# A change to a kernel

A Trainium2 kernel in Tile. Each change is traced through the code before it is run; then its result is given, and at the end why.

## The inputs

From the reference program:

~~~python
D_MODEL = 1024
BATCH = 1
SEQ = 512
DEPTH = 2
MLA_HEADS = 8
MLA_NOPE = 64
MLA_ROPE = 32
MLA_V = 64
Q_LORA = 384
KV_LORA = 256
MLA_WIDTH = MLA_HEADS * MLA_V
DIL_PAIRS = ((128, 1), (512, 4), (2048, 16))
DIL_GROUPS = 3
DIL_HEADS = 8
DIL_HD = 64
DIL_WIDTH = DIL_HEADS * DIL_HD
ROT_DIM = DIL_HD // 4
MIX_WIDTH = MLA_WIDTH + DIL_WIDTH
ROPE_THETA = 500000.0
Q_BLOCK = 128
EPS = 1e-6
IN_SPLITS = (Q_LORA, KV_LORA, MLA_ROPE, MLA_WIDTH, 3 * DIL_GROUPS * DIL_WIDTH, DIL_WIDTH)
IN_WIDTH = Q_LORA + KV_LORA + MLA_ROPE + MLA_WIDTH + 3 * DIL_GROUPS * DIL_WIDTH + DIL_WIDTH
GRID_W = 64
CTX_LEN = 256
N_Q_HEADS = 8
N_KV_HEADS = 2
HEAD_DIM = 64
Q_PER_KV = N_Q_HEADS // N_KV_HEADS
ATTN_WIDTH = N_Q_HEADS * HEAD_DIM
KV_WIDTH = N_KV_HEADS * HEAD_DIM
ROPE_THETA_2 = 10000.0
POOL_WINDOWS = (2, 4, 8, 16)
POOL_GROUP = 128
POOL_WIDTH = POOL_GROUP * len(POOL_WINDOWS)
SG_GROUPS = 4
SG_GROUP_WIDTH = 128
SG_CHUNK = 128
SG_WIDTH = SG_GROUPS * SG_GROUP_WIDTH
CONV_K = 3
def setup_inputs(seed=0):
    out = dict(first_inputs(seed))
    for name, value in second_inputs(seed + 1).items():
        if name != "x":
            out[name + "_2"] = value
    return out
def setup_inputs(seed=0):
    import zlib
    import numpy as np
    out = dict(_drawn_inputs(seed))
    spreads = {}
    factors = {'norm_g': 8.0,
     'q_norm_g': 8.0,
     'kv_norm_g': 8.0,
     'ctx_2': 5.451,
     'q_gain_2': 8.0,
     'k_gain_2': 8.0,
     'sg_gain_2': 4.651,
     'router_g_b_2': 20.897,
     'router_e_b_2': 22.484,
     'sg_b_2': 3.356}
    for name, (base, spread) in spreads.items():
        noise = np.random.default_rng([zlib.crc32(name.encode()), seed]).standard_normal(out[name].shape)
        drawn = base * np.exp(spread * noise) if base else spread * noise
        out[name] = __import__('jax').numpy.asarray(drawn.astype(out[name].dtype))
    for name, factor in factors.items():
        out[name] = (out[name] * factor).astype(out[name].dtype)
    return out
~~~

## The kernel

This version passes the check below. Parts that the changes do not touch are left out, as marked.

~~~python
import ml_dtypes
import numpy as np
import concourse.bass as bass
import concourse.tile as tile
from concourse import mybir
F32 = mybir.dt.float32
F32R = mybir.dt.float32r
BF16 = mybir.dt.bfloat16
I32 = mybir.dt.int32
U32 = mybir.dt.uint32
AF = mybir.ActivationFunctionType
ALU = mybir.AluOpType
AX = mybir.AxisListType
PSUM = bass.MemoryType.PSUM
DRAM = bass.MemoryType.DRAM
TAGS = {}
P = 128
S = 512
D = 1024
EPS = 1e-6
BIG = 1e30
DIL_SCALE = 64 ** -0.5
# ... lines 23 to 44 left out
    for L in range(2):
# ... lines 46 to 93 left out
        for L in range(2)
# ... lines 95 to 135 left out
    for L in range(2):
# ... lines 137 to 144 left out
def constants():
# ... lines 146 to 151 left out
    cd, sd = tables(S, 16, 500000.0)
    cl = np.arange(S).reshape(P, 4).T.reshape(-1)
# ... lines 154 to 158 left out
    cm, sm = tables(S, 32, 500000.0)
# ... lines 160 to 169 left out
    for r in range(4):
# ... lines 171 to 173 left out
        ok = (np.abs(key - (P * i + t)[:, None]) <= 64) & (key >= 0) & (key < S)
# ... lines 175 to 178 left out
    rows = S // 64
    half = 32
    inv2 = (np.float32(10000.0) ** (-np.arange(0, half, 2, dtype=np.float32) / np.float32(half))).astype(np.float32)
    row = np.repeat(np.arange(rows, dtype=np.float32), 64)
    colp = np.tile(np.arange(64, dtype=np.float32), rows)
    ang = np.stack([row[:, None] * inv2, colp[:, None] * inv2], axis=1)
# ... lines 185 to 187 left out
    tt = np.arange(S)
    ic = []
    for w in (2, 4, 8, 16):
        ic.append(1.0 / (np.clip(tt + w - w // 2, 0, S) - np.clip(tt - w // 2, 0, S)))
# ... lines 192 to 195 left out
    info = np.zeros((P, 4, 16, 3), np.float32)
    info[..., 0] = np.arange(P)[:, None, None]
    info[..., 1] = (P * np.arange(4) - 4096)[None, :, None]
    c["info"] = info.astype(bf)
    c["iota"] = np.tile(np.arange(P), (P, 1)).astype(bf)
    c["dil_mask"] = m.astype(bf)
    return c
LATE = ("v4", "sB", "gk", "ss8", "ss", *(f"rs_{c}{n}" for c in "vyhu" for n in "1n"))
# ... lines 204 to 228 left out
class K:
    def __init__(self, tc, ins, sb, ps, dr):
        self.tc, self.nc, self.I, self.sb, self.ps, self.dr = tc, tc.nc, ins, sb, ps, dr
# ... lines 232 to 235 left out
        self.of = {}
        self.mod = {}
        self.v4 = ("v4", 10)
        self.n = 0
        self.flip = 0
    def nm(self, s):
        self.n += 1
        return f"{s}_{self.n}"
    def t(self, shape, tag, bufs, dt=F32):
        pool = self.sb if tag in ("wraw", "whi", "wlo", "cath", "catl") else self.two if tag == "big" else self.of.get(tag, self.pool)
        if TAGS is not None:
            n = int(np.prod(shape[1:])) * (2 if dt == BF16 else 4)
            key = (pool.name, tag)
            TAGS[key] = max(TAGS.get(key, 0), n * bufs)
        return pool.tile(shape, dt, tag=tag, bufs=bufs, name=self.nm(tag))
    def phase(self, name, *groups):
        return Phase(self, name, groups)
    def const(self, key, shape, dt=F32, src=None):
        tl = self.sb.tile(shape, dt, tag="c_" + key, bufs=1, name="c_" + key)
        self.nc.sync.dma_start(tl, self.I[key] if src is None else src)
        return tl
    def arrive(self, halves=2):
        for _ in range(halves):
            if self.tail is not None:
# ... lines 260 to 270 left out
    def bank(self, tag, dt=F32):
        bufs = {"mm": 3, "s": 2, "pt": 2, "av": 1}[tag]
        return self.ps.tile([P, 512], dt, tag=tag, bufs=bufs, name=self.nm("ps" + tag))
# ... lines 274 to 277 left out
    def weights(self, src, off, n, gate=None, raw=None, sub=None, tag=None):
        nc = self.nc
        if raw is None:
            raw = self.raw(src, off, n)
        if gate is not None:
            m = gate.shape[-1]
            r3 = raw.rearrange("p (a b) -> p a b", b=m)
            nc.gpsimd.tensor_tensor(r3, r3, gate.unsqueeze(1).to_broadcast([P, n // m, m]), ALU.mult)
        hi = self.t([P, n], *(tag or ("whi", 3)), F32R)
        lo = self.t([P, n], *(tag or ("wlo", 3)), F32R)
        self.split_to(hi, lo, raw, sub)
        if self.extra is not None:
            next(self.extra, None)
        return hi, lo
    def mm3(self, out, lhs, rhs, first, last):
        mm = self.nc.tensor.matmul
        mm(out, lhs[0], rhs[0], start=first, stop=False)
        mm(out, lhs[0], rhs[1], start=False, stop=False)
        mm(out, lhs[1], rhs[0], start=False, stop=last)
    def fm(self, w, nk, rhs):
        acc = self.bank("mm")
        for c in range(nk):
            wc = (w[0][:, c * P : (c + 1) * P], w[1][:, c * P : (c + 1) * P])
            self.mm3(acc, wc, rhs[c], c == 0, c == nk - 1)
        return acc
    def copy(self, out, in_):
        self.flip ^= 1
        if self.flip:
            self.nc.scalar.activation(out, in_, AF.Copy)
        else:
            self.nc.vector.tensor_copy(out, in_)
    def rsqrt(self, ss, n, eps=True):
# ... lines 310 to 317 left out
        v.tensor_scalar(y.bitcast(I32), x.bitcast(I32), -0.5, float(0x5F3759DF), op0=ALU.mult, op1=ALU.add)
        v.tensor_scalar(h, x, -0.5, None, op0=ALU.mult)
        for _ in range(3):
# ... lines 321 to 327 left out
    def split_to(self, hi, lo, src, sub=None):
        self.nc.scalar.activation(hi, src, AF.Copy)
        (sub or self.nc.vector).tensor_tensor(lo, src, hi.bitcast(F32), ALU.subtract)
    def transpose_norm(self, xn, hT, i):
        nc = self.nc
        for q in range(2):
            pt = self.bank("pt")
# ... lines 335 to 339 left out
            ks = slice(4 * q, 4 * q + 4)
            self.split_to(hT[0][:, ks, c0 : c0 + P], hT[1][:, ks, c0 : c0 + P], src)
def run(g):
    for _ in g:
        pass
def weave(units, fill):
    total, done, j = sum(c for c, _ in fill), 0.0, 0
# ... lines 347 to 352 left out
def block1_layer(k, L, x, hT):
    nc, I, t, fm = k.nc, k.I, k.t, k.fm
    ident = k.ident
    if L:
        gB = t([P, D], "v4", 10)
# ... lines 358 to 362 left out
    def wc_weights(half):
        return [
            k.weights(I["wc"][L], half * 2688 + k0_ * 336, nk * 336, raw=raws[k0_ // 3] if half == 0 else None,
                      tag=("v4", 10) if half == 0 and k0_ < 6 else None)
            for k0_, nk in chunks
        ]
    def latents(half, i):
        acc = k.bank("mm")
        for c in range(8):
            w = wc[half][c // 3]
            o = (c % 3) * 336
            k.mm3(acc[:, 0:336], tok(c, slice(i * P, (i + 1) * P)),
                  (w[0][:, o : o + 336], w[1][:, o : o + 336]), c == 0, c == 7)
        k.copy(cts[i][:, half * 336 : (half + 1) * 336], acc[:, 0:336])
    wc = [wc_weights(0)] if L else []
    ctp = [t([P, 2, 672], "PT", 2) for _ in range(2)]
# ... lines 379 to 396 left out
    def qk(hp):
        out = qks[hp] = {}
        tiles = []
        R = []
        def block(b):
# ... lines 402 to 404 left out
            acc = fm(k.weights(I["wqk"][L], (hp * 6 + b) * 1024, 1024), 8, hfm)
            if (tt, g) == (1, 0):
# ... lines 407 to 410 left out
                nc.scalar.activation(body, acc, AF.Copy)
            else:
                dst = body = t([P, 512], "qk", 10)
                nc.scalar.activation(
                    dst.rearrange("p (r l) -> p r l", r=4),
                    acc.rearrange("p (l r) -> p r l", r=4),
                    AF.Copy,
                    scale=-DIL_SCALE if tt == 0 else 1.0,
# ... lines 419 to 424 left out
        def rope():
            dil_cs = t([P, 2, 512], "v4", 10)
            nc.sync.dma_start(dil_cs, I["dil_cs"])
            for j in range(2):
# ... lines 429 to 434 left out
                else:
                    for sl, perm in ((slice(0, 32), "p (r l) -> p r l"), (slice(32, 64), "p (r l) -> p l r")):
# ... lines 437 to 443 left out
    def vproj(half):
        vs = vss[half] = {}
        ws = {}
        def tile(g, i):
            if i == 0:
                base = (half * 3 + g) * 2048
                ws[g] = [k.weights(I["wv"][L], base + c * 1024, 1024) for c in range(2)]
                vs[g] = t([P, 4, 256], "v4", 10)
            acc = k.bank("mm")
            sl = slice(i, 512, 4) if g else slice(i * P, (i + 1) * P)
            for c in range(8):
                w, o = ws[g][c // 4], (c % 4) * 256
                k.mm3(acc[:, 0:256], tok(c, sl), (w[0][:, o : o + 256], w[1][:, o : o + 256]), c == 0, c == 7)
            if g:
                nc.scalar.activation(vs[g][:, i, :], acc[:, 0:256], AF.Copy, scale=0.5)
            else:
                for src, dst in ((0, 64), (64, 0)):
                    nc.scalar.activation(vs[g][dst : dst + 64, (i + (src > 0)) % 4, :], acc[src : src + 64, 0:256], AF.Copy, scale=0.5)
        return [(2.6, lambda g=g, i=i: tile(g, i)) for g in (1, 2, 0) for i in range(4)]
    def gate(which, hp):
        def step():
            acc = fm(k.weights(I["wg"][L], (which * 4 + hp) * 1024, 1024), 8, hfm)
            sg = gates[(which, hp)] = t([P, 512], "gc", 2)
            nc.scalar.activation(sg, acc, AF.Tanh, scale=0.5)
            nc.vector.scalar_tensor_tensor(sg, sg, 1.0, acc, op0=ALU.add, op1=ALU.mult)
        return [(5.1, step)]
    def wout(grp, ws=None):
        ws = ws or []
        def tile(i):
            if not ws:
                ws.extend(k.weights(I["wo"][L], grp * 2048 + n * 1024, 1024) for n in range(2))
            cat = cats[grp]
            for n in range(2):
                acc = k.bank("mm")
                for b in range(2):
                    cs = slice(i * P, (i + 1) * P)
                    w = ws[n]
                    k.mm3(acc, (cat[0][:, b, cs], cat[1][:, b, cs]),
                          (w[0][:, b * 512 : (b + 1) * 512], w[1][:, b * 512 : (b + 1) * 512]), b == 0, b == 1)
                xs = x[:, i, n * 512 : (n + 1) * 512]
                nc.vector.tensor_tensor(xs, acc, xs, ALU.add)
        return [(2.6, lambda i=i: tile(i)) for i in range(4)]
    def proj(hp):
        w = []
        def query():
            w.append(k.weights(I["wm"][L], 1792 + hp * 640, 640))
            qa = fm(w[0], 3, cT[0:3])
            for e in range(2):
                h = 2 * hp + e
                q = t([96, 512], "qk", 10)
                nc.scalar.activation(q[0:64, :], qa[e * 64 : e * 64 + 64, :], AF.Copy, scale=-MLA_SCALE)
# ... lines 495 to 505 left out
    def steps(fill):
        for _, s in fill:
# ... lines 508 to 514 left out
    for i in range(4):
        junk = t([P, 512], "pr", 3)
        nc.scalar.activation(junk[:, 0:384], cts[i][:, 0:384], AF.Square, scale=float(384 ** -0.5), accum_out=ss[:, i : i + 1])
        nc.scalar.activation(junk[:, 0:256], cts[i][:, 384:640], AF.Square, scale=float(256 ** -0.5), accum_out=ss[:, 4 + i : 5 + i])
# ... lines 519 to 528 left out
    def latent(b):
        pt = k.bank("pt")
        for i in range(4):
            nc.tensor.transpose(pt[:, i * P : (i + 1) * P], cts[i][:, b * P : (b + 1) * P], ident)
        c_ = t([P, 2, 512], "v4", 10, F32R)
        nc.scalar.activation(c_[:, 0, :], pt, AF.Copy, scale=gs[:, b : b + 1])
        nc.vector.scalar_tensor_tensor(c_[:, 1, :], pt, gs[:, b : b + 1], c_[:, 0, :].bitcast(F32), op0=ALU.mult, op1=ALU.subtract)
# ... lines 536 to 549 left out
    nc.vector.tensor_tensor(ko[:, :, 0:16], ko[:, :, 0:16], kt_, ALU.subtract)
# ... lines 551 to 553 left out
    pt = k.bank("pt")
# ... lines 555 to 559 left out
    w2 = k.weights(I["wm"][L], 768, 1024)
# ... lines 561 to 565 left out
    mcs = t([P, 2, 512], "v4", 10)
# ... lines 567 to 572 left out
    nc.vector.tensor_tensor(o1, o1, t1, ALU.subtract)
    nc.vector.tensor_tensor(o2, o2, t2, ALU.add)
    for half in range(2):
        v = t([P, 4, 256], "v4", 10)
        for i in range(4):
            acc = k.bank("mm")
            for c in range(2):
                o = half * 512 + c * 256
                ct = cT[3 + c]
                k.mm3(acc[:, 0:256], (ct[0][:, i * P : (i + 1) * P], ct[1][:, i * P : (i + 1) * P]),
                      (w2[0][:, o : o + 256], w2[1][:, o : o + 256]), c == 0, c == 1)
            nc.scalar.activation(v[:, i, :], acc[:, 0:256], AF.Copy, scale=0.5)
# ... lines 585 to 587 left out
    def softmax(pr, bias, src):
        l = t([P, 1], "l", 4)
        nc.scalar.activation(pr, src, AF.Exp, scale=-1.0, bias=bias, accum_out=l)
# ... lines 591 to 593 left out
    heads = [Head() for _ in range(16)]
    def scores(u):
# ... lines 596 to 599 left out
        rows = slice(e * 64, e * 64 + 64)
        if i == 0:
            hd.PT, hd.pr = t([P, 4, 512], "PT", 2), {}
        sp = k.bank("s")
        mn = t([P, 1], "mn", 4)
        cs = slice(i * P, (i + 1) * P)
# ... lines 606 to 611 left out
        else:
# ... lines 613 to 615 left out
            for j in range(4):
                nc.tensor.matmul(
                    sp[32 * j : 32 * j + 32, 0:256],
                    q0[rows, i * P + 32 * j : i * P + 32 * j + 32],
                    k0[rows, P * j : P * j + 256],
                    start=True, stop=True, tile_position=(e * 64, 32 * j),
                )
            nc.tensor.matmul(sp[:, 256:384], q1[rows, cs], k1[rows, cs], start=True, stop=True)
            nc.tensor.matmul(sp[:, 384:512], q2[rows, cs], k2[rows, cs], start=True, stop=True)
# ... lines 625 to 628 left out
    def transposed(u):
        h, i = u // 4, u % 4
        hd = heads[h]
        pt = k.bank("pt")
        for j in range(4):
            nc.tensor.transpose(pt[:, j * P : (j + 1) * P], hd.pr[i][:, j * P : (j + 1) * P], ident)
        if h < 8:
            dst = hd.PT[:, :, i * P : (i + 1) * P]
        else:
            dst = hd.PT[:, i, :].rearrange("p (j q) -> p j q", j=4)
        k.copy(dst, pt.rearrange("p (j q) -> p j q", j=4))
    def values(h):
        dil, hh = h // 8, h % 8
        e, hp = hh % 2, hh // 2
        rows = slice(e * 64, e * 64 + 64)
        if e == 0:
            k.av = k.bank("av")
        av, PT = k.av, heads[h].PT
        o = av[rows, :]
        hc = (hh % 4) * 64
        if not dil:
            for kt in range(4):
                nc.tensor.matmul(o, vm[hh // 4][:, kt, hc : hc + 64], PT[:, kt, :], start=kt == 0, stop=kt == 3)
        else:
            vs = vss[hh // 4]
            for g in (1, 2):
                for r in range(4):
                    nc.tensor.matmul(
                        o[:, r * P : (r + 1) * P],
                        vs[g][:, r, hc : hc + 64],
                        PT[:, r, (g + 1) * P : (g + 2) * P],
                        start=g == 1 and r == 0, stop=False,
                    )
            for i in range(4):
                for j in range(2):
                    nc.tensor.matmul(
                        o.rearrange("p (r l) -> p r l", r=4)[:, :, 32 * i : 32 * i + 32],
                        vs[0][:, (i + j) % 4, hc : hc + 64],
                        PT[:, :, j * P + 32 * i : j * P + 32 * i + 32],
                        start=False, stop=i == 3 and j == 1,
                    )
        if e == 1:
# ... lines 671 to 677 left out
            if hp % 2 == 0:
                cats[grp] = (t([P, 2, 512], "cath", 1, F32R), t([P, 2, 512], "catl", 1, F32R))
            cat = cats[grp]
            k.split_to(cat[0][:, hp % 2, :], cat[1][:, hp % 2, :], sg)
    def unit(u):
        if u < 64:
            scores(u)
        if 2 <= u < 66:
            transposed(u - 2)
        if u >= 6 and (u - 3) % 4 == 3:
# ... lines 688 to 700 stand in the diff
    )
    steps(proj(0))
    steps(gate(0, 0))
    for w, fill in enumerate(fills):
        n = 8 if w < 7 else 11
        weave([lambda u=u: unit(u) for u in range(8 * w, 8 * w + n)], fill)
    if L:
        k.kvw = [k.weights(I["ew"], c * 1024, 1024) for c in range(2)]
    w3 = wout(3, [k.weights(I["wo"][L], 6144 + n * 1024, 1024, tag=("v4", 10) if n else None) for n in range(2)])
    def tail():
        for _, s in w3:
# ... lines 712 to 719 left out
def adaln(k, rows):
    nc, I, t = k.nc, k.I, k.t
    def cond(key):
        c = t([P, D], "sB" if key == "c" else "v4", 1 if key == "c" else 10)
        th = t([P, D], "v4", 10)
        nc.sync.dma_start(c, I[key].to_broadcast([P, D]))
        nc.scalar.activation(th, c, AF.Tanh, scale=0.5)
        nc.vector.scalar_tensor_tensor(c, th, 1.0, c, op0=ALU.add, op1=ALU.mult)
        return c
    for _ in range(8):
# ... lines 730 to 732 left out
    for L in range(2):
# ... lines 734 to 742 left out
        for j in (*range(16, 48), *range(16)):
# ... lines 744 to 747 left out
            if L == 0 and j < 16:
                junk = t([P, D], "v4", 10)
# ... lines 750 to 752 left out
        nc.vector.scalar_tensor_tensor(mf, mf, 0.5, b, op0=ALU.mult, op1=ALU.add)
        if L == 0:
            nc.vector.scalar_tensor_tensor(mcf, mcf, 0.5, b[:, 0:16], op0=ALU.mult, op1=ALU.add)
            nc.vector.scalar_tensor_tensor(mc[:, 1, :], mc[:, 1, :], 1.0, g[:, 0, :], op0=ALU.add, op1=ALU.mult)
            crow = k.dr.tile([2, D], F32, name="crow")
            nc.gpsimd.dma_start(crow.rearrange("v (p j) -> p v j", p=P), mc)
            rows["ctx"] = crow
        for v, n in ((1, 0), (4, 1)):
            nc.vector.scalar_tensor_tensor(m[:, v, :], m[:, v, :], 1.0, g[:, n, :], op0=ALU.add, op1=ALU.mult)
# ... lines 762 to 767 stand in the diff
    return o
def rms(k, src, tag=None):
    xn = k.t([P, D], *(tag or k.v4))
    ss = k.t([P, 1], "ss", 2)
    k.nc.scalar.activation(xn, src, AF.Square, scale=float(D ** -0.5), accum_out=ss)
    return xn, k.rsqrt(ss, 1)
def modulated(k, src, A, sh, tag=None, add=None):
    xn, rs = rms(k, src, tag)
    k.nc.vector.scalar_tensor_tensor(xn, src, rs, A, op0=ALU.mult, op1=ALU.mult)
    (add or k.nc.vector).tensor_tensor(xn, xn, sh, ALU.add)
    return xn
def new_cat(k, last=False):
    if last:
        return (k.t([P, 2, 512], "cath", 1, F32R), k.t([P, 2, 512], "catl", 1, F32R))
    return (k.t([P, 2, 512], "cbth", 2, F32R), k.t([P, 2, 512], "cbtl", 2, F32R))
def wout2(k, src, grp, cat, x, g1B):
    ws = [k.weights(src, (grp * 2 + n) * 1024, 1024, gate=g1B[:, n * 512 : (n + 1) * 512]) for n in range(2)]
    def tiles():
        for i in range(4):
            for n in range(2):
                acc = k.bank("mm")
                for b in range(2):
                    cs = slice(i * P, (i + 1) * P)
                    w = ws[n]
                    k.mm3(acc, (cat[0][:, b, cs], cat[1][:, b, cs]),
                          (w[0][:, b * 512 : (b + 1) * 512], w[1][:, b * 512 : (b + 1) * 512]), b == 0, b == 1)
                xs = x[:, i, n * 512 : (n + 1) * 512]
                k.nc.vector.tensor_tensor(xs, acc, xs, ALU.add)
                yield
    return tiles()
def token_acc(k, ws, lhs, nk):
    acc = k.bank("mm")
    for c in range(nk):
        w = ws[c // 4]
        o = (c % 4) * 256
        k.mm3(acc[:, 0:256], lhs(c), (w[0][:, o : o + 256], w[1][:, o : o + 256]), c == 0, c == nk - 1)
    return acc
def tokmajor(k, ws, lhs, nk, dst):
    k.copy(dst, token_acc(k, ws, lhs, nk)[:, 0:256])
def hparts(hT):
    fmv = [(hT[0][:, c, :], hT[1][:, c, :]) for c in range(8)]
    def tok(i):
        sl = slice(i * P, (i + 1) * P)
        return lambda c: (hT[0][:, c, sl], hT[1][:, c, sl])
    return fmv, tok
def ctx_steps(k):
    nc, I, t = k.nc, k.I, k.t
    xs, aT, mods = {}, {}, []
    Tc = {}
    def norm(i):
        if i == 0:
            mods.extend((brow(k, k.rows["ctx"], 1), brow(k, k.rows["ctx"], 0)))
            Tc["gk"] = t([P, 64], "gk", 1)
            nc.sync.dma_start(Tc["gk"], I["qkg"][1:2, :].to_broadcast([P, 64]))
        xc = t([P, D], "v4", 10)
        nc.sync.dma_start(xc, I["ctx"][i * P : (i + 1) * P, :])
        xs[i] = modulated(k, xc, *mods)
    def transposed(i):
        aT[i] = [t([P, 8, P], "v4", 10, F32R) for _ in range(2)]
        k.transpose_norm(xs[i], aT[i], 0)
    def project(i):
        if i == 0:
            Tc["t"] = t([P, D], "v4", 10)[:, 0:512].rearrange("p (i n) -> p i n", i=2)
# ... lines 831 to 833 left out
        sq = t([P, D], "v4", 10)[:, 0:128]
        nc.scalar.activation(sq, T[:, i, 0:128], AF.Square, scale=0.125)
# ... lines 836 to 844 left out
    def keys():
        T = Tc["t"]
        pt = k.bank("pt")
        for i in range(2):
            nc.tensor.transpose(pt[:, i * P : (i + 1) * P], T[:, i, 0:128], k.ident)
        KcT = t([P, D], "v4", 10)[:, 0:256]
        nc.scalar.activation(KcT, pt[:, 0:256], AF.Copy)
# ... lines 852 to 854 left out
def twice(k, dst, src):
    for half in (slice(0, 64), slice(64, 128)):
        k.nc.scalar.activation(dst[0][half, :], src, AF.Copy)
        k.nc.vector.tensor_tensor(dst[1][half, :], src, dst[0][half, :].bitcast(F32), ALU.subtract)
def even_mixer(k, x, rows):
    nc, I, t = k.nc, k.I, k.t
    v, ident = nc.vector, k.ident
    hT = [t([P, 8, 512], "big", 2, F32R) for _ in range(2)]
    fgB = t([P, D], *k.v4)
    nc.sync.dma_start(fgB, I["final_g"].to_broadcast([P, D]))
    A, sh = brow(k, rows[0], 1), brow(k, rows[0], 0)
    def normed(i):
        xi, u, xn, ss = x[:, i, :], t([P, D], *k.v4), t([P, D], *k.v4), t([P, 2], "ss2", 2)
        nc.scalar.activation(xn, xi, AF.Square, scale=float(D ** -0.5), accum_out=ss[:, 0:1])
        v.tensor_tensor(u, xi, fgB, ALU.mult)
        nc.scalar.activation(xn, u, AF.Square, scale=float(D ** -0.5), accum_out=ss[:, 1:2])
# ... lines 871 to 876 left out
        nc.scalar.activation(xi, u, AF.Copy, scale=rs[:, 0:1])
# ... lines 878 to 888 left out
    g1B = t([P, D], *k.v4)
    nc.sync.dma_start(g1B, rows[0][2:3, :].to_broadcast([P, D]))
    T = [t([P, 640], "T", 4) for _ in range(4)]
    V = t([P, 4, P], "V", 1)
    ss = t([P, 40], "ss40", 1)
    def finish(h0, nh):
        hs = slice(h0 * 64, (h0 + nh) * 64)
        for i in range(4):
            sq = t([P, 768], "pr", 3)[:, 0 : nh * 64]
            nc.scalar.activation(sq, T[i][:, hs], AF.Square, scale=0.125)
# ... lines 899 to 905 left out
            r1, r2 = (t([P, 192], "r", 2)[:, 0 : nh * 32].rearrange("p (h a d) -> p h a d", h=nh, a=2) for _ in range(2))
# ... lines 907 to 910 left out
            v.tensor_tensor(x1, x1, r1, ALU.subtract)
# ... lines 912 to 916 left out
    def normal(i, xn):
        k.transpose_norm(xn, hT, i)
        acc = token_acc(k, k.kvw, tok(i), 8)
        k.copy(T[i][:, 0:128], acc[:, 0:128])
        k.copy(V[:, i, :], acc[:, 128:256])
# ... lines 922 to 928 left out
    def pool_means(b):
        acc = k.fm(k.weights(I["ew"], (6 + b) * 1024, 1024), 8, hfm)
        p = t([P, 640], *k.v4)
        nc.gpsimd.memset(p[:, 48:64], 0.0)
        nc.gpsimd.memset(p[:, 576:592], 0.0)
        nc.scalar.activation(p[:, 64:576], acc, AF.Copy)
        src, lag = p, [(-1, 0), (-1, 1), (-2, 2), (-4, 4)]
        margin = [0, 1, 3, 7]
        for lev in range(b + 1):
            dst = t([P, 640], *k.v4)
# ... lines 939 to 945 left out
        nc.gpsimd.tensor_tensor(p[:, 64:576], ic, p[:, 64:576], ALU.subtract)
        pooled[b] = p
    def pool_mix(b):
# ... lines 949 to 951 left out
        y = k.bank("mm")
        nc.tensor.matmul(y, pw[:, b * P : (b + 1) * P], pooled[b][:, 64:576], start=True, stop=True)
        hi, lo = cat[0][:, b % 2, :], cat[1][:, b % 2, :]
        nc.scalar.activation(hi, y, AF.Copy, scale=psc[:, b : b + 1])
        v.scalar_tensor_tensor(lo, y, psc[:, b : b + 1], hi.bitcast(F32), op0=ALU.mult, op1=ALU.subtract)
    def wout(grp):
        tiles = []
        def half(i):
            if i == 0:
                tiles.append(wout2(k, I["mo"][0], grp, cats[grp], x, g1B))
            next(tiles[0])
        return [(1.3, lambda i=i: half(i)) for i in range(8)]
    Qs, prs, PTs = {}, {}, {}
    def queries(hp):
        ptq = k.bank("pt")
        for i in range(4):
            nc.tensor.transpose(ptq[:, i * P : (i + 1) * P], T[i][:, (hp + 1) * P : (hp + 2) * P], ident)
        for e in range(2):
            rows_ = slice(e * 64, e * 64 + 64)
            Q = Qs[(hp, e)] = t([P, 512], "Q", 4, F32R)
            nc.scalar.activation(Q[0:64, :], ptq[rows_, :], AF.Copy, scale=-0.125)
            v.scalar_tensor_tensor(Q[64:128, :], ptq[rows_, :], -0.125, Q[0:64, :].bitcast(F32), op0=ALU.mult, op1=ALU.subtract)
    def scores(u):
        hp, i, e = u // 8, u % 8 // 2, u % 2
        g, cs = hp // 2, slice(i * P, (i + 1) * P)
        sx, sc = k.bank("s"), k.bank("mm")
# ... lines 978 to 987 left out
        nc.scalar.activation(pr[:, 0:512], sx, AF.Exp, scale=-1.0, bias=mn[:, 2:3], accum_out=l[:, 0:1])
        nc.scalar.activation(pr[:, 512:768], sc[:, 0:256], AF.Exp, scale=-1.0, bias=mn[:, 2:3], accum_out=l[:, 1:2])
# ... lines 990 to 992 left out
    def transposed(u):
        PT = PTs[u] = t([P, 6, P], "PT", 4)
        for nk, o in ((4, 0), (2, 4)):
            pt = k.bank("pt")
            for j in range(nk):
                nc.tensor.transpose(pt[:, j * P : (j + 1) * P], prs[u][:, (o + j) * P : (o + j + 1) * P], ident)
            k.copy(PT[:, o : o + nk, :], pt[:, 0 : nk * P].rearrange("p (j q) -> p j q", j=nk))
    def values(u):
        hp, i = u // 8, u % 8 // 2
        g, cs = hp // 2, slice(i * P, (i + 1) * P)
        if i == 0:
            k.av = k.bank("av")
# ... lines 1005 to 1008 left out
        if i == 3:
# ... lines 1010 to 1012 left out
            k.split_to(cat[0][:, hp % 2, :], cat[1][:, hp % 2, :], k.av)
# ... lines 1014 to 1025 left out
    Kc = [(t([P, 256], "Kc", 4, F32R), t([P, 256], "Kc", 4, F32R)) for _ in range(2)]
    ckv = t([P, 512], "ckv", 1)
    nc.sync.dma_start(ckv, k.ctx_kv)
    Kx = [(t([P, 512], "Kx", 4, F32R), t([P, 512], "Kx", 4, F32R)) for _ in range(2)]
    ptx = k.bank("pt")
# ... lines 1031 to 1037 left out
    means = lambda b: (5.1, lambda: pool_means(b))
    mix = lambda b: (0.9, lambda: pool_mix(b))
    q = lambda hp: (0.5, lambda: queries(hp))
    fills = (
        [q(1), means(2), means(3)],
        [q(2), mix(0), mix(1)] + wout(2),
        [q(3), mix(2), mix(3)] + wout(3),
        wout(0) + [(1.3, lambda: router(k, 0))],
    )
    for w, fill in enumerate(fills):
# ... lines 1048 to 1062 stand in the diff
    g1B = t([P, D], "v4", 7)
    nc.sync.dma_start(g1B, rows[1][2:3, :].to_broadcast([P, D]))
    sgg = t([P, 512], "gc", 2)
    nc.sync.dma_start(sgg, I["sgg"].to_broadcast([P, 512]))
    sgw = t([P, 4, P], "gc", 2)
    nc.sync.dma_start(sgw, I["sgw"])
    sgb = t([P, 4, P], "rope", 3)
    nc.sync.dma_start(sgb, I["sgb"].to_broadcast([P, 512]))
    cw = t([P, 4, 3], "cw", 1)
    nc.sync.dma_start(cw, I["cw"])
    v = t([P, 4, 512], "PT", 2)
# ... lines 1074 to 1078 left out
    for i in range(4):
        sq = t([P, 512], "pr", 3)
        nc.scalar.activation(sq, v[:, i, :], AF.Square, scale=float(P ** -0.5))
# ... lines 1082 to 1089 left out
    def conv(b, cat):
        hx = t([P, 512], "qk", 8)
        nc.scalar.activation(hx, block(0, b), AF.Copy)
# ... lines 1093 to 1101 left out
        k.split_to(cat[0][:, b % 2, :], cat[1][:, b % 2, :], zc)
    def spatial(g, cat):
        s = k.bank("s")
# ... lines 1105 to 1110 left out
        k.split_to(cat[0][:, g % 2, :], cat[1][:, g % 2, :], y)
    for part, grp0 in ((conv, 2), (spatial, 0)):
        for half in range(2):
            last = part is spatial and half == 1
            if last:
                router(k, 1)
            cat = new_cat(k, last)
# ... lines 1118 to 1120 left out
            if last:
                k.tail = tail
            else:
                run(tail)
def router(k, L):
    nc = k.nc
    rb = k.rb = k.two.tile([P, 20], F32, tag="rb", bufs=1, name=k.nm("rb"))
    rw = k.t([P, 160], "rws", 1)
    nc.sync.dma_start(rw, k.I["rw"][L][:, 160:320])
    nc.sync.dma_start(rb, k.I["rb"][L].to_broadcast([P, 20]))
    shift = k.bank("mm")[:, 0:20]
    for c in range(8):
# ... lines 1133 to 1139 stand in the diff
    k.v4 = ("v4", 3)
    ident = k.ident
    v = nc.vector
    small = lambda shape, nm, dt=F32: t(shape, nm, 1, dt)
    iota, tri, info = small([P, P], "iota", BF16), small([P, 2 * P + 19], "tri", BF16), small([P, 4, 16, 3], "info", BF16)
    A, sh = brow(k, rows[L], 4), brow(k, rows[L], 3)
    for tl, nm_ in ((iota, "iota"), (tri, "tri"), (info, "info")):
        nc.sync.dma_start(tl, I[nm_])
    rb = k.rb
# ... lines 1149 to 1155 stand in the diff
    ss, lg, rank = small([P, 4], "sm"), small([P, 4, 20], "lg"), small([P, 4, 20], "rank")
    G, Ab, pos = small([P, 4, 4], "G"), small([P, 4, 16], "Ab", BF16), small([P, 4, 16], "pos")
    rss, tTs, lgp = [], {}, {}
    def turned(i, src, dst):
        tT = tTs[i] = dst.rearrange("p (c t) -> p c t", c=8)
        for q in range(2):
            pt = k.bank("pt")
            for j in range(4):
                nc.tensor.transpose(pt[:, j * P : (j + 1) * P], src[:, (4 * q + j) * P : (4 * q + j + 1) * P], ident)
            nc.scalar.activation(tT[:, 4 * q : 4 * q + 4, :], pt.rearrange("p (k t) -> p k t", k=4), AF.Copy)
    def logits(i):
        lgp[i] = k.bank("s" if i == 3 else "mm")[:, 0:20]
        for c in range(8):
            nc.tensor.matmul(lgp[i], tTs[i][:, c, :], rw[:, c * 20 : (c + 1) * 20], start=c == 0, stop=c == 7)
    def head(i):
        nc.scalar.activation(xgs[i], x[:, i, :], AF.Square, scale=float(D ** -0.5), accum_out=ss[:, i : i + 1])
        v.tensor_tensor(ys[i], x[:, i, :], A, ALU.mult)
    def modulate(i, engine):
        if engine is v:
            v.scalar_tensor_tensor(ys[i], ys[i], rss[i], sh, op0=ALU.mult, op1=ALU.add)
        else:
            nc.scalar.activation(ys[i], ys[i], AF.Copy, scale=rss[i])
            engine.tensor_tensor(ys[i], ys[i], sh, ALU.add)
        nc.sync.dma_start(tscr[i * P : (i + 1) * P, :], ys[i])
    def route(i):
# ... lines 1181 to 1185 left out
        v.tensor_tensor(eq, other, mine, ALU.is_equal)
# ... lines 1187 to 1191 left out
        v.tensor_scalar(G[:, i, :], rank[:, i, 0:4], 0.0, None, op0=ALU.is_equal)
        Gb = G[:, i, :].unsqueeze(2).to_broadcast([P, 4, 4])
        v.scalar_tensor_tensor(Ab[:, i, :].rearrange("p (g e) -> p g e", e=4), r[:, 1:5, :], 2.0, Gb, op0=ALU.is_lt, op1=ALU.mult)
        o = rt[:, i * 16 : i * 16 + 16]
        for j in range(i):
            nc.tensor.matmul(o, tri[:, P : 2 * P], Ab[:, j, :], start=j == 0, stop=False)
        nc.tensor.matmul(o, tri[:, 0:P], Ab[:, i, :], start=i == 0, stop=True)
        v.tensor_scalar(pos[:, i, :], Ab[:, i, :], -8192.0, 8192.0, op0=ALU.mult, op1=ALU.add)
        v.tensor_tensor(pos[:, i, :], pos[:, i, :], o, ALU.add)
        v.scalar_tensor_tensor(info[:, i, :, 2:3].rearrange("p (g e) o -> p g (e o)", e=4), r[:, 1:5, :], 1.0, Gb, op0=ALU.is_equal, op1=ALU.mult)
# ... lines 1202 to 1204 left out
    def places(dst, e_pos, e_info):
        oh = t([P, 4, P], "oh", 2, BF16)
        nc.tensor.matmul(dst, tri[:, P : 2 * P], tri[:, 2 * P + 16 :], start=True, stop=False)
        for i in range(4):
            v.tensor_scalar(oh[:, i, :], iota, e_pos[:, i, :], None, op0=ALU.is_equal)
            nc.tensor.matmul(dst, oh[:, i, :], e_info[:, i, :], start=False, stop=i == 3)
    def indices(src, n, nm):
        gi, di = t([P, n], nm + "g", 5, U32), t([P, n], nm + "d", 5, U32)
        with nc.allow_low_precision(reason="sums of small whole numbers"):
# ... lines 1214 to 1216 left out
    idx = []
    def place(e0, n):
        pix = rt[:, 64:112].rearrange("p (e c) -> p e c", c=3)
        for e in range(e0, e0 + n):
            places(pix[:, e, :], pos[:, :, e : e + 1], info[:, :, e, :])
        gi, di = indices(pix[:, e0 : e0 + n, :], n, "ix")
        idx.extend((gi[:, j : j + 1], di[:, j : j + 1]) for j in range(n))
    fetched = []
    def fetch(gi):
        xg = xgs[len(fetched) % 4]
        fetched.append(xg)
        nc.gpsimd.indirect_dma_start(
            out=xg, out_offset=None, in_=tscr, in_offset=bass.IndirectOffsetOnAxis(ap=gi, axis=0),
            bounds_check=S - 1, oob_is_err=False,
        )
        return xg
    wsrc = lambda e: I["me"][L * 16 + e]
    def gate_up(e):
        raw = t([P, 4096], "big", 2) if e % 4 < 2 else t([P, 4096], "bigm", 2)
        for c2 in range(2):
            hs = slice(c2 * 2048, (c2 + 1) * 2048)
# ... lines 1238 to 1243 left out
    with tc.manual_schedule(engines={mybir.EngineType.PE, mybir.EngineType.Pool, mybir.EngineType.Activation}):
# ... lines 1245 to 1274 left out
        xg0 = fetch(idx[0][0])
        split0(2)
    def store(y, di):
        nc.gpsimd.indirect_dma_start(
            out=ybuf, out_offset=bass.IndirectOffsetOnAxis(ap=di, axis=0), in_=y, in_offset=None,
            bounds_check=2 * S - 1, oob_is_err=False,
        )
    def hidden(gu):
        th = t([P, 256], "pr", 2)
        nc.scalar.activation(th, gu[:, 0:256], AF.Tanh, scale=0.5)
# ... lines 1285 to 1287 left out
    g2B = brow(k, rows[L], 5)
    def up(e):
        xg = fetch(idx[e][0]) if e else xg0
        xT = (t([P, 8, P], "xTh", 2, F32R), t([P, 8, P], "xTl", 2, F32R))
        for q in range(2):
            pt = k.bank("pt")
            for j in range(4):
                nc.tensor.transpose(pt[:, j * P : (j + 1) * P], xg[:, (4 * q + j) * P : (4 * q + j + 1) * P], ident)
            ks = slice(4 * q, 4 * q + 4)
            k.split_to(xT[0][:, ks, :], xT[1][:, ks, :], pt.rearrange("p (k t) -> p k t", k=4))
        gu = k.bank("s")
        raw = gate_up(e) if e else raw0
        for c1 in range(4):
            w = pre[c1] if e == 0 and c1 < 3 else k.weights(None, 0, 1024, raw=raw[:, c1 * 1024 : (c1 + 1) * 1024])
            for cc in range(2):
                c = c1 * 2 + cc
                k.mm3(gu, (xT[0][:, c, :], xT[1][:, c, :]),
                      (w[0][:, cc * 512 : (cc + 1) * 512], w[1][:, cc * 512 : (cc + 1) * 512]), c == 0, c == 7)
        hm = hidden(gu)
        return hm
    def down(e, hm):
        pt = k.bank("pt")
        for j in range(2):
            nc.tensor.transpose(pt[:, j * P : (j + 1) * P], hm[:, j * P : (j + 1) * P], ident)
        hs = t([P, 256], "hs", 2)
        nc.scalar.activation(hs, pt[:, 0:256], AF.Copy)
        y = t([P, D], "y", 4)
        ws = t([P, 1024], "wraw", 4), t([P, 1024], "wraw", 4)
        for n, w in enumerate(ws):
            nc.sync.dma_start(w, wsrc(e)[:, 4096 + n * 1024 : 4096 + (n + 1) * 1024])
        for n, w in enumerate(ws):
            acc = k.bank("mm")
            for c in range(2):
# ... lines 1321 to 1327 stand in the diff
    r5 = rank.rearrange("p i (g e) -> p i g e", e=4)[:, :, 1:5, :]
    Gb = G.unsqueeze(3).to_broadcast([P, 4, 4, 4])
    gm, ge, gs = small([P, 4], "gm"), small([P, 4, 4], "ge"), small([P, 4], "gsum")
    v.tensor_reduce(gm, lg[:, :, 0:4], AX.X, ALU.max)
    v.tensor_tensor(ge, lg[:, :, 0:4], gm.unsqueeze(2).to_broadcast([P, 4, 4]), ALU.subtract)
    nc.scalar.activation(ge, ge, AF.Exp)
    v.tensor_reduce(gs, ge, AX.X, ALU.add)
    E1, E2 = small([P, 4, 16], "E1"), small([P, 4, 16], "E2")
    E1v, E2v = (E.rearrange("p i (g e) -> p i g e", e=4) for E in (E1, E2))
    v.tensor_scalar(E1v, r5, 0.0, None, op0=ALU.is_equal)
    v.tensor_scalar(E2v, r5, 1.0, None, op0=ALU.is_equal)
    v.tensor_tensor(E2, E2, E1, ALU.subtract)
    v.tensor_tensor(E2v, E2v, Gb, ALU.mult)
    v.tensor_tensor(E2v, E2v, L5[:, :, 1:5, :], ALU.mult)
    wt = k.two.tile([P, 2, 4], F32, name=k.nm("wt"))
    e2 = small([P, 4], "e2")
    v.tensor_reduce(e2, E2, AX.X, ALU.add)
    nc.scalar.activation(e2, e2, AF.Exp)
    v.scalar_tensor_tensor(gs, e2, 1.0, gs, op0=ALU.add, op1=ALU.mult)
    v.reciprocal(gs, gs)
    v.tensor_scalar(wt[:, 0, :], gs, 0.5, None, op0=ALU.mult)
    v.tensor_tensor(wt[:, 1, :], wt[:, 0, :], e2, ALU.mult)
    total = k.bank("mm")
    for j in range(4):
        nc.tensor.matmul(total[:, 0:16], tri[:, P : 2 * P], Ab[:, j, :], start=j == 0, stop=j == 3)
    most = small([P, 1], "most")
# ... lines 1354 to 1369 stand in the diff
            for part in range(1, 4):
                ps_ = t([P, 4, 1], "vpos", 1)
                v.tensor_scalar(ps_, pos[:, :, bass.ds(ev, 1)], -float(P * part), None, op0=ALU.add)
                px = k.bank("av")
                places(px[:, 0:3], ps_, inf)
                gi, di = indices(px[:, 0:3].rearrange("p (e c) -> p e c", c=3), 1, "iv")
                xg = fetch(gi)
                xT = t([P, 8, P], "xTh", 2)
                for q in range(2):
                    pt = k.bank("pt")
                    for j in range(4):
                        nc.tensor.transpose(pt[:, j * P : (j + 1) * P], xg[:, (4 * q + j) * P : (4 * q + j + 1) * P], ident)
                    k.copy(xT[:, 4 * q : 4 * q + 4, :], pt.rearrange("p (k t) -> p k t", k=4))
                gu = k.bank("s")
# ... lines 1384 to 1389 left out
                hm = hidden(gu)
                pt = k.bank("pt")
                for j in range(2):
                    nc.tensor.transpose(pt[:, j * P : (j + 1) * P], hm[:, j * P : (j + 1) * P], ident)
                hs = t([P, 256], "pr", 2)
                k.copy(hs, pt[:, 0:256])
                y = t([P, D], "y", 4)
                for n in range(2):
                    raw = t([P, 1024], "wraw", 4)
                    o0 = 4096 + n * 1024
                    nc.sync.dma_start(raw, I["me"][bass.ds(ev + L * 16, 1), :, o0 : o0 + 1024].rearrange("o p n -> p (o n)"))
                    acc = k.bank("mm")
                    for c in range(2):
                        nc.tensor.matmul(acc, hs[:, c * P : (c + 1) * P], raw[:, c * 512 : (c + 1) * 512], start=c == 0, stop=c == 1)
# ... lines 1404 to 1420 stand in the diff
        tc.tile_pool(name="sb", bufs=1) as sb,
        tc.tile_pool(name="ps", bufs=1, space=PSUM) as ps,
        tc.tile_pool(name="dr", bufs=1, space=DRAM) as dr,
    ):
        k = K(tc, I, sb, ps, dr)
        x = sb.tile([P, 4, D], F32, name="x")
        def dump():
# ... lines 1428 to 1433 stand in the diff
            nc.sync.dma_start(k.dil_mask, I["dil_mask"])
            k.mla_cs_tm = k.pool.tile([P, 2, 4, 16], F32, name="mla_cs_tm")
            nc.sync.dma_start(k.mla_cs_tm, I["mla_cs_tm"])
        with k.phase("two"):
            k.two = k.pool
            with tc.manual_schedule(engines={mybir.EngineType.PE, mybir.EngineType.SP}):
                first = Phase(k, "one", (), True)
                late = Phase(k, "late", (LATE,), False, "right")
                first.__enter__()
                late.__enter__()
                hT = [k.t([P, 8, 512], "big", 2, F32R) for _ in range(2)]
                k.rows = rows
                k.extra = adaln(k, rows)
                k.late = tables
                k.gB = k.t([P, D], "v4", 10)
# ... lines 1449 to 1454 left out
                def turn():
                    if not opened:
                        first.close()
                        opened.append(Phase(k, "early", (EARLY,), False).__enter__())
                        k.v4 = ("e4", 7)
                    else:
                        late.close()
                        opened.append(Phase(k, "even", (), True, "right").__enter__())
                k.turn = turn
                for L in range(2):
                    block1_layer(k, L, x, hT)
                    k.late = None
                k.extra = None
                even_mixer(k, x, rows)
                for ph in reversed(opened):
                    ph.close()
# ... lines 1471 to 1481 stand in the diff
                moe(k, 1, x, rows, out)
def kernel(**inputs):
    import concourse.bacc as bacc
    from concourse.bass_utils import run_bass_kernel_spmd
    arrays = {f"in_{n}_dram": np.ascontiguousarray(a) for n, a in {**layout(inputs), **constants()}.items()}
    nc = bacc.Bacc("TRN2", target_bir_lowering=False, num_devices=1)
    ins = {
        n[3:-5]: nc.dram_tensor(n, a.shape, mybir.dt.from_np(a.dtype), kind="ExternalInput").ap()
        for n, a in arrays.items()
    }
    out = nc.dram_tensor("out_0_dram", (S, D), F32, kind="ExternalOutput").ap()
# ... lines 1493 to 1495 left out
    return r.results[0]["out_0_dram"].reshape(1, S, D)
~~~

## The check

Each version is built for the chip and then run in the instruction-level simulator with its race detector on. The run must end, and the outputs must be finite and agree with the reference within bounds. A version can fail by a data race, a semaphore race, a deadlock, NaN or inf, wrong values, a read of memory that it has not written, or a refusal by the build. The simulator fills memory that was never written with NaN and refuses most reads of bytes that still belong to an earlier tile. Tile gives a tile its slot at its first write; tiles of one tag take their slots in the order in which the code first writes them, while other ready work may be reordered; a deadlock over slots is found when the kernel is built. The race detector takes semaphore waits and drains, with what follows from them, as order. Queue order serves between TensorE's matmuls and transposes, except in the row-tile case below; on another engine it does not order a compute instruction's write after an earlier compute instruction's read, whatever the distance. It also counts as data races, when nothing orders them, two engines on one PSUM bank and 32-partition quadrant, reads included; two matmuls from different row tiles of one tiling mode into one bank and quadrant; and two Pool instructions in which different Q7 cores both read or both write the same 16 partitions, the cores being counted from each operand's start partition. A wait on an engine's compute instruction covers its earlier compute instructions. Most reads of SBUF or PSUM bytes last written under another tensor's name are refused, padding included.

## Change 1, to the kernel above

~~~diff
--- before.py
+++ after.py
@@ -688,13 +688,14 @@
             values((u - 3) // 4)
     qk_ = [qk(hp) for hp in range(4)]
     ctx = [] if L == 0 else ctx_steps(k)
+    zero = (0.1, lambda: clear(k, k.ybuf[L], t([P, D], "v4", 10), nc.scalar))
     w2 = wout(2)
     fills = (
         proj(1) + v0[6:10] + gate(0, 1),
         proj(2) + v0[10:12] + gate(0, 2),
         proj(3) + qk_[0][0:2] + gate(0, 3) + wout(0),
         qk_[0][2:6] + v1[0:4] + gate(1, 0),
-        qk_[1] + gate(1, 1) + wout(1),
+        [zero] + qk_[1] + gate(1, 1) + wout(1),
         qk_[2] + v1[4:12],
         qk_[3] + ctx[0:2] + gate(1, 2) + w2[0:2],
         gate(1, 3) + ctx[2:4] + w2[2:4],
@@ -762,6 +763,10 @@
         r = k.dr.tile([6, D], F32, name=f"mrow_{L}")
         nc.gpsimd.dma_start(r.rearrange("v (p j) -> p v j", p=P), m)
         rows[L] = r
+def clear(k, ybuf, z, queue):
+    k.nc.gpsimd.memset(z, 0.0)
+    for j in range(8):
+        queue.dma_start(ybuf[j * P : (j + 1) * P, :], z)
 def brow(k, rows, v):
     o = k.t([P, D], *k.v4)
     k.nc.sync.dma_start(o, rows[v : v + 1, :].to_broadcast([P, D]))
@@ -1048,15 +1053,12 @@
         n = 8 if w < 3 else 12
         weave([lambda u=u: unit(u) for u in range(8 * w, 8 * w + n)], fill)
     k.tail = wout2(k, I["mo"][0], 1, cats[1], x, g1B)
-def odd_mixer(k, x, rows, combine):
+def odd_mixer(k, x, rows):
     nc, I, t = k.nc, k.I, k.t
     hT = [t([P, 8, 512], "big", 2, F32R) for _ in range(2)]
     k.v4 = ("v4", 7)
     A, sh = brow(k, rows[1], 1), brow(k, rows[1], 0)
-    y0 = [t([P, 2, D], "PT", 2) for _ in range(2)]
-    y1 = [t([P, D], nm, 2) for nm in ("cbth", "cbtl", "cbth", "cbtl")]
     def normed(i):
-        combine(i, lambda c, i: y1[i] if c else y0[i // 2][:, i % 2, :])
         return modulated(k, x[:, i, :], A, sh)
     k.norms(normed, lambda i, xn: k.transpose_norm(xn, hT, i))
     hfm, tok = hparts(hT)
@@ -1133,7 +1135,7 @@
         nc.tensor.matmul(shift, k.mod[L][:, 3, c : c + 1].to_broadcast([P, P]), rw[:, c * 20 : (c + 1) * 20], start=c == 0, stop=c == 7)
     nc.vector.tensor_tensor(rb, rb, shift, ALU.add)
 SMALL = ("iota", "tri", "info", "rw", "lg", "sm", "cmp", "rank", "G", "E1", "E2", "gm", "ge", "gsum", "e2",
-         "Ab", "pos", "most", "over", "oh", "ixg", "ixd", "vinf", "vpos", "ivg", "ivd",
+         "Ab", "pos", "most", "over", "oh", "row", "spread", "w15", "w2", "ixg", "ixd", "vinf", "vpos", "ivg", "ivd",
          "rs_v2", "rs_y2", "rs_h2", "rs_u2")
 def moe(k, L, x, rows, out):
     nc, I, t, tc = k.nc, k.I, k.t, k.tc
@@ -1149,7 +1151,7 @@
     rw = small([P, 160], "rw")
     nc.sync.dma_start(rw, I["rw"][L][:, 0:160])
     tscr = k.dr.tile([S, D], F32, name=f"tscr{L}")
-    ybuf = k.dr.tile([2 * S, D], F32, name=f"ybuf{L}")
+    ybuf = k.ybuf[L]
     xgs = [t([P, D], "xg", 4) for _ in range(4)]
     ys = [t([P, D], "y", 4) for _ in range(4)]
     rt = k.bank("av")
@@ -1321,7 +1323,9 @@
                 nc.tensor.matmul(acc, hs[:, c * P : (c + 1) * P], w[:, c * 512 : (c + 1) * 512], start=c == 0, stop=c == 1)
             ns = slice(n * 512, (n + 1) * 512)
             v.tensor_tensor(y[:, ns], acc, g2B[:, ns], ALU.mult)
-        store(y, idx[e][1])
+        if e < 15:
+            store(y, idx[e][1])
+        return y
     hm = up(0)
     place(1, 3)
     L5 = lg.rearrange("p i (g e) -> p i g e", e=4)
@@ -1354,16 +1358,49 @@
     v.tensor_reduce(most, total[:, 0:16], AX.X, ALU.max)
     over = small([P, 1], "over", I32)
     v.tensor_scalar(over, most, -float(P), 0.0, op0=ALU.add, op1=ALU.max)
-    for e in range(16):
+    reg = nc.values_load(over[0:1, 0:1], min_val=0, max_val=S)
+    for e in range(15):
         if e < 3:
             place(4 * e + 4, 4)
-        nxt = up(e + 1) if e < 15 else None
-        down(e, hm)
-        hm = nxt
+        if e == 3:
+            row = small([P, 1], "row")
+            v.tensor_copy(row, idx[15][0])
+            spread = t([P, 4, P], "spread", 1, F32R)
+            for i in range(4):
+                v.tensor_scalar(spread[:, i, :], iota, row, -float(P * i), op0=ALU.subtract, op1=ALU.is_equal)
+            w15, w2 = small([P, 4], "w15"), small([P, 4], "w2")
+            sec = info[:, :, 15, 2]
+            v.tensor_tensor(w15, Ab[:, :, 15], sec, ALU.subtract)
+            v.tensor_tensor(w15, w15, wt[:, 0, :], ALU.mult)
+            v.tensor_tensor(w2, sec, wt[:, 1, :], ALU.mult)
+            v.tensor_tensor(w15, w15, w2, ALU.add)
+        if e < 14:
+            nxt = up(e + 1)
+            down(e, hm)
+            hm = nxt
+    down(14, hm)
+    hm = up(15)
     if out is None:
         k.ahead = [k.weights(I["ow"], c * 1024, 1024) for c in range(2)]
-    reg = nc.values_load(over[0:1, 0:1], min_val=0, max_val=S)
+    def combine(i, c, y, split):
+        nc.sync.dma_start(y, ybuf[c * S + i * P : c * S + (i + 1) * P, :])
+        xi, w = x[:, i, :], wt[:, c, i : i + 1]
+        if split:
+            nc.scalar.activation(y, y, AF.Copy, scale=w)
+            nc.gpsimd.tensor_tensor(xi, xi, y, ALU.add)
+        else:
+            v.scalar_tensor_tensor(xi, y, w, xi, op0=ALU.mult, op1=ALU.add)
+    yt = [t([P, 4, D], "big", 2) for _ in range(2)]
+    for i in range(4):
+        for c in range(2):
+            combine(i, c, yt[c][:, i, :], c == 1)
+    y = down(15, hm)
+    yh, yl = t([P, D], "xg", 4, F32R), t([P, D], "y", 4, F32R)
+    for n in range(2):
+        ns = slice(n * 512, (n + 1) * 512)
+        k.split_to(yh[:, ns], yl[:, ns], y[:, ns])
     with tc.If(reg > 0):
+        clear(k, ybuf, t([P, D], "y", 4), nc.sync)
         with tc.For_i(0, 16, 1) as ev:
             inf = t([P, 4, 3], "vinf", 1, BF16)
             v.tensor_copy(inf, info[:, :, bass.ds(ev, 1), :].rearrange("p i o c -> p i (o c)"))
@@ -1404,17 +1441,22 @@
                     ns = slice(n * 512, (n + 1) * 512)
                     v.tensor_tensor(y[:, ns], acc, g2B[:, ns], ALU.mult)
                 store(y, di)
-    def combine(i, tile):
-        for c in range(2):
-            y = tile(c, i)
-            nc.sync.dma_start(y, ybuf[c * S + i * P : c * S + (i + 1) * P, :])
-            v.scalar_tensor_tensor(x[:, i, :], y, wt[:, c, i : i + 1], x[:, i, :], op0=ALU.mult, op1=ALU.add)
+        for i in range(4):
+            for c in range(2):
+                combine(i, c, t([P, D], "y", 4), False)
+    def last(i):
+        for n in range(2):
+            ns = slice(n * 512, (n + 1) * 512)
+            acc = k.bank("mm")
+            nc.tensor.matmul(acc, spread[:, i, :], yh[:, ns], start=True, stop=False)
+            nc.tensor.matmul(acc, spread[:, i, :], yl[:, ns], start=False, stop=True)
+            v.scalar_tensor_tensor(x[:, i, ns], acc, w15[:, i : i + 1], x[:, i, ns], op0=ALU.mult, op1=ALU.add)
     if out is None:
-        return combine
-    yt = [t([P, 4, D], "bigm", 2) for _ in range(2)]
+        k.last = last
+        return
     for i in range(4):
-        combine(i, lambda c, i: yt[c][:, i, :])
-        nc.sync.dma_start(out[i * P : (i + 1) * P, :], x[:, i, :])
+        last(i)
+        (nc.scalar if i % 2 else nc.sync).dma_start(out[i * P : (i + 1) * P, :], x[:, i, :])
 def body(tc, I, out, stop=None):
     nc = tc.nc
     with (
@@ -1428,6 +1470,7 @@
             for i in range(4):
                 nc.sync.dma_start(out[i * P : (i + 1) * P, :], x[:, i, :])
         k.ctx_kv = dr.tile([P, 512], F32, name="ctx_kv")
+        k.ybuf = [dr.tile([2 * S, D], F32, name=f"ybuf{L}") for L in range(2)]
         rows = {}
         def tables():
             k.dil_mask = k.pool.tile([P, 4, 512], BF16, name="dil_mask")
@@ -1471,11 +1514,11 @@
             if stop == "h0m":
                 return dump()
             with k.phase("moe0", SMALL, ("v4",), ("xg",), ("y",), ("bigm",)):
-                combine = moe(k, 0, x, rows, None)
+                moe(k, 0, x, rows, None)
             if stop == "h1":
                 return dump()
             with k.phase("odd", ("PT", "gc", "rope", "pr", "qk", "k0"), ("v4",)):
-                odd_mixer(k, x, rows, combine)
+                odd_mixer(k, x, rows)
             if stop == "h1m":
                 return dump()
             with k.phase("moe1", SMALL, ("v4",), ("xg",), ("y",), ("bigm",)):
~~~

### Trace

1. The hunks, in order.
- `block1_layer`: `zero` takes one "v4" tile [P, 1024] and calls `clear` on `k.ybuf[L]`. It goes first in fill 4.
- `clear`: a Pool memset and eight DMAs, rows 0 to 1023.
- `odd_mixer`: the argument `combine`, the tiles `y0` and `y1`, and the call in `normed` go.
- `SMALL`: gains "row", "spread", "w15", "w2".
- `moe`: `ybuf` comes from `k.ybuf`. `down` stores only for `e < 15` and returns `y`. The expert loop is unrolled at its end, and `spread` and `w15` are built at e == 3. `values_load` moves up. `combine` runs before `down(15)`. `yh` and `yl` use tags "xg" and "y". The If gains a clear and a second combine.
- `last` adds expert 15 by matmul. With `out is None` it is put in `k.last`.
- `body`: creates `k.ybuf` and drops the returned `combine`.

2. Is `ybuf` written before it is read? `k.ybuf` is built in `body` before any layer. The block1 layers L = 0 and L = 1 each run fill 4, and `ybuf[j * P : (j + 1) * P, :]` for j = 0..7 covers 1024 rows. Experts 0 to 14 then overwrite their rows, and the rows of expert 15 stay 0.0. The combine adds w * 0 for those. Tile orders the clear, the indirect stores and the loads on the one DRAM tile. This closes.

3. Can the "v4" tile of `zero` block? It is written by one memset and read by eight DMAs on the scalar queue, with no dependence on later work. The `rope` step in the same fill takes a "v4" slot too, so a free slot is needed there anyway, and the zero tile frees itself. No cycle is visible.

4. Is `spread` right? `idx` is filled by `place(0..)`, `place(1, 3)`, and `place(4 * e + 4, 4)` at e = 0, 1, 2, so `idx[15]` exists at e = 3. The "ixg" tag has 5 buffers and there are 5 groups. For i = 0 the test is iota - row == 0, for i = 3 it is iota - row == -384, that is, t + 384 == row. So `spread[s, i, t]` is 1 when slot s holds token 128i + t. With the stationary operand transposed, `last` gives each token row the `y` of its slot. `iota` in bf16 holds 0..127 exactly. An empty slot must have an index above 511, as `bounds_check=S - 1` on the gather suggests; the lines of `indices` are left out.

5. Are the weights right? `Ab` is 1 for both choices and `info[..., 2]` is 1 for the second. `w15` is (Ab - sec) * wt0 + sec * wt1. `wt` is written before the loop. A token beyond place 127 has weight but no column in `spread`, so it adds 0 here and is handled in the If. This closes.

6. Does `yh` find a slot in "xg"? Four `xgs` fill the four slots. `fetch` uses index `len(fetched) % 4`: expert 0 takes 0, expert 7 takes 3, expert 15 takes 3. In the If the traced parts take lengths 16, 17, 18, which are `xgs[0]`, `[1]`, `[2]`. So `xgs[3]` has its last reader in `up(15)`, and its slot is free for `yh`. The other three stay live. No deadlock.

7. Does "y" suffice? `yl` holds one of 4 slots through the If. `y` of `down(15)` is read for the last time by `split_to`. The clear tile, the loop's three tiles and the eight combine tiles share three slots and each is consumed before the next needs it. This closes.

8. Is "big" free for `yt`? Experts 12 and 13 used "big", and 14 and 15 use "bigm" (e % 4 of 2 and 3). Both "big" tiles have had their last reader before `down(14)` ends. The size 4 * 1024 * 4 bytes equals that of [P, 4096]. The loads wait for the store of expert 14, which waits for nothing after it. The weight loads of `down(15)` come behind them in the code, at worst a delay without a cycle.

9. Operands. `nc.gpsimd.tensor_tensor(xi, xi, y, ALU.add)` has SBUF only, with every operand at partition 0. The scalar copy with `scale=w` is a [P, 1] operand. The matmul writes one bank, 512 fp32, with `start=True` on the first and accumulation on the second, in queue order on TensorE. `mm` is a bank tag of its own, evacuated by VectorE under Tile's waits. The PSUM rules of the Trainium skill (one bank per output, first matmul clears the bits) are kept.

10. The overflow path. The first combine has already added the values of `ybuf`. In the If `clear` zeroes all 1024 rows, the loop stores only the places from 128 on, and the second combine adds those. Nothing is added twice. `over` is written before the moved `values_load`. This closes.

11. SBUF space. `spread` adds 2048 bytes and the three small tiles little. The total of the moe phase cannot be formed from the printed lines.

12. Who adds expert 15? In layer 1 `out` is given, so `for i in range(4): last(i)` runs before each output DMA. This is complete. In layer 0 the code is `k.last = last` followed by `return`. The store of expert 15 is suppressed by `if e < 15`, so its rows in `ybuf` are zero, and the only carrier of its output for places up to 127 is `last`. Is `k.last` called? `body` now calls `moe(k, 0, x, rows, None)` and then `odd_mixer(k, x, rows)`. The new `normed` holds only `return modulated(k, x[:, i, :], A, sh)`. The other printed lines of `odd_mixer`, `router` and `norms`' caller have no `last(`. The lines inside `K.norms` are left out, but they are unchanged, and before the change nothing printed set `k.last`.

13. Could an unseen place make the call? It would have to be in unchanged code that already used a name this diff introduces. The tiles it would read, `spread`, `w15`, `yh` and `yl`, belong to the "moe0" phase, closed before "odd" opens, so a late call would come after their pools had closed. The printed code therefore never adds the output of expert 15 for places up to 127 in layer 0.

14. What is lost? Each token whose top two include expert 15, at a place up to 127, lacks w15 * g2 * y in `x`. With 512 tokens and two choices over 16 experts the mean load is 64 tokens per expert; the enlarged router biases skew this, and the drawn load is not shown. The value stays finite. The old path stored `down(15)` and combined it in `normed`, so the reference holds the term. `x` then feeds the odd mixer and the second moe, which spread the error, possibly with changed routes.

15. Weighing. Slots, ordering, indices and the If close. The remaining fault is step 12, present on every schedule: the term of expert 15 in layer 0 is computed, split into `yh` and `yl`, and dropped. No NaN and no unwritten read come from it. The forecast is finite but wrong values, with the residual doubt in how many tokens choose expert 15 and in unseen space.

Verdict before the run: it gives wrong values (chance of passing: 7 in 100).

### Result

The version deadlocked.

~~~text
DeadlockException: Deadlock detected!
Tile y_3568_17137 (needed by I-17136, BassTileConditionalBlock from kernel.py::1402) is waiting for a slot of tag 'y' of pool 'moe13' (bufs=4); only 1 of that tag's slots is held (by y_3567_17131), but this control-flow block can't start until as many are free as its body uses.
If the tiles on a line above must be live at the same time, raise bufs= for their tag or give some of them another tag.
  line 1536, in kernel: with tile.TileContext(nc) as tc:
~~~

## Trying a fix

The message sets `y_3568_17137`, the first "y" tile of the block at line 1402, against bufs=4 with one slot held by `y_3567_17131`. The latter is `yl`, allocated just before `with tc.If(reg > 0)` and read after it by `last`. The body allocates one clear tile, three traced loop tiles and eight combine tiles, twelve in all, so the block likely asks for all four slots before starting. `yl` cannot go until `last` has run, behind the block. Step 7 counted reuse inside the body, not this entry condition. `yl` therefore needs a tag the printed body never allocates: "v4" has three buffers of this size, and only `g2B` is still needed there. `yh` in "xg" is safe. Step 12's dropped layer 0 term is mended too, inside the phase owning its tiles.

~~~diff
--- before.py
+++ after.py
@@ -1396,5 +1396,5 @@
             combine(i, c, yt[c][:, i, :], c == 1)
     y = down(15, hm)
-    yh, yl = t([P, D], "xg", 4, F32R), t([P, D], "y", 4, F32R)
+    yh, yl = t([P, D], "xg", 4, F32R), t([P, D], "v4", 3, F32R)
     for n in range(2):
         ns = slice(n * 512, (n + 1) * 512)
@@ -1452,10 +1452,8 @@
             nc.tensor.matmul(acc, spread[:, i, :], yl[:, ns], start=False, stop=True)
             v.scalar_tensor_tensor(x[:, i, ns], acc, w15[:, i : i + 1], x[:, i, ns], op0=ALU.mult, op1=ALU.add)
-    if out is None:
-        k.last = last
-        return
     for i in range(4):
         last(i)
-        (nc.scalar if i % 2 else nc.sync).dma_start(out[i * P : (i + 1) * P, :], x[:, i, :])
+        if out is not None:
+            (nc.scalar if i % 2 else nc.sync).dma_start(out[i * P : (i + 1) * P, :], x[:, i, :])
 def body(tc, I, out, stop=None):
     nc = tc.nc
~~~

No tile of tag "y" is then live across the If, so its body can have all four slots. `yl` takes the slot of `A` or `sh`, both read only during routing, and `g2B` keeps its own; bufs and size stay unchanged, so no space is added. Layer 0 now adds expert 15 before `odd_mixer` reads `x`. The risks are a left-out "v4" or "xg" allocation in the loop, and an unseen fault in `spread` or its index convention. Chance of passing: 77 in 100.

The patched version passed the check.

The pass confirms that with `yl` outside "y" the block can start, for the check; the patched version was not run on a chip. No run tested the `last` hunk alone. That `A` and `sh` are read only during routing rests partly on left-out lines. The patch cures the fault and gives up only the deferral through `k.last`, which nothing printed called. Tag "big", whose `yt` tiles have their last use before `down(15)` in the code, was another candidate for `yl`. No run tried it, and some lines of the block's body are left out.

## Why change 1 failed

The deciding rule comes from the message: a control-flow block whose body requests new tiles of a tag starts only when as many of that tag's slots are free as its body uses for them, so a tile that is needed until after the block takes one away for good.

The full cycle is in layer 1, where `last` is called. In layer 0 of the failing version nothing printed reads `yl` after the block.

The kernel before the change used "y" in the body too, but no "y" tile was live across the If.

On a chip. The build stops while the instructions are being ordered, so no program exists and nothing reaches a chip.

The trace in hindsight. Step 7 went wrong: "The clear tile, the loop's three tiles and the eight combine tiles share three slots and each is consumed before the next needs it." It assumed that a slot could be recycled inside the block as in straight-line code, and never asked what the block needs in order to start. Tile's If is scheduled as one discrete unit, which should have prompted the count of free slots at entry: three against four.

Step 6 did the liveness check for "xg", whose tag the printed body does not request, so its finding stands.

Step 12's second fault is likely real but was not run: nothing printed calls `k.last`, and the build stopped first. The patched version does not have it, since it calls `last(i)` in both layers. Step 15 repeated the error of step 7 in "Slots, ordering, indices and the If close", and so it ranked that numerical fault first.

To carry over. When a change keeps a tile live across a control-flow block, such as this `tc.If`, whose body requests the same tag, count the slots free at the block's entry against those the body uses, instead of relying on reuse inside it.
